# A change to a kernel

A Trainium2 kernel in raw Bass. Each change is traced through the code before it is run; then its result is given, and at the end why.

## The inputs

From the reference program:

~~~python
D_MODEL = 1024
BATCH = 1
SEQ = 512
DEPTH = 1
CHUNK = 64
CONV_WIDTH = 512
CONV_KERNEL = 31
RWKV_WIDTH = 512
RWKV_HEAD = 64
RWKV_HEADS = RWKV_WIDTH // RWKV_HEAD
LORA_W = 64
LORA_A = 64
LORA_G = 128
N_EXPERTS = 64
TOP_K = 8
N_GROUPS = 8
TOPK_GROUPS = 4
D_EXPERT = 256
D_SHARED = 256
ROUTED_SCALE = 2.5
EXPERT_BLOCK = 256
RMS_EPS = 1e-6
LN_EPS = 1e-5
GN_EPS = 64e-5
COL_CONV = 2 * CONV_WIDTH
COL_RWKV = 3 * RWKV_WIDTH + LORA_W + LORA_A + LORA_G
COL_GATE = 2 * D_MODEL
D_IN = COL_CONV + COL_RWKV + COL_GATE
kernel_name = 'hybrid_conv_rwkv7_moe_stream_encoder'
_drawn_inputs = setup_inputs
def setup_inputs(seed: int = 0) -> dict:
    key = jax.random.key(seed)
    keys = jax.random.split(key, 40)
    counter = [0]
    def nk():
        k = keys[counter[0]]
        counter[0] += 1
        return k
    def nrm(shape, scale):
        return jax.random.normal(nk(), shape, jnp.float32) * scale
    def gain(shape):
        return 1.0 + nrm(shape, 0.05)
    L, D, CW, RW = DEPTH, D_MODEL, CONV_WIDTH, RWKV_WIDTH
    return {
        'x': nrm((BATCH, SEQ, D), 1.0),
        'c': nrm((BATCH, D), 1.0),
        'w_ada': nrm((L, D, 6 * D), 0.5 * D ** -0.5),
        'b_ada': nrm((L, 6 * D), 0.02),
        'norm_mix_pre': gain((L, D)),
        'norm_mix_post': gain((L, D)),
        'norm_ffn_pre': gain((L, D)),
        'norm_ffn_post': gain((L, D)),
        'w_in': nrm((L, D, D_IN), D ** -0.5),
        'mu_shift': jax.random.uniform(nk(), (L, COL_RWKV), jnp.float32),
        'conv_w': nrm((L, CONV_KERNEL, CW), CONV_KERNEL ** -0.5),
        'conv_b': nrm((L, CW), 0.02),
        'conv_ln_g': gain((L, CW)),
        'conv_ln_b': nrm((L, CW), 0.02),
        'p_conv': nrm((L, CW, D), CW ** -0.5),
        'w0': nrm((L, RW), 1.0) - 1.5,
        'w2': nrm((L, LORA_W, RW), LORA_W ** -0.5),
        'a0': nrm((L, RW), 0.5),
        'a2': nrm((L, LORA_A, RW), 0.5 * LORA_A ** -0.5),
        'g2': nrm((L, LORA_G, RW), LORA_G ** -0.5),
        'k_k': 0.85 + nrm((L, RW), 0.05),
        'k_a': gain((L, RW)),
        'r_k': nrm((L, RWKV_HEADS, RWKV_HEAD), 0.1),
        'gn_g': gain((L, RW)),
        'gn_b': nrm((L, RW), 0.02),
        'p_rwkv': nrm((L, RW, D), RW ** -0.5),
        'w_o': nrm((L, D, D), D ** -0.5),
        'w_router': nrm((L, D, N_EXPERTS), D ** -0.5),
        'b_router': nrm((L, N_EXPERTS), 0.01),
        'we_gate': nrm((L, N_EXPERTS, D, D_EXPERT), D ** -0.5),
        'we_up': nrm((L, N_EXPERTS, D, D_EXPERT), D ** -0.5),
        'we_down': nrm((L, N_EXPERTS, D_EXPERT, D), D_EXPERT ** -0.5),
        'ws_gate': nrm((L, D, D_SHARED), D ** -0.5),
        'ws_up': nrm((L, D, D_SHARED), D ** -0.5),
        'ws_down': nrm((L, D_SHARED, D), D_SHARED ** -0.5),
    }
def setup_inputs(seed=0):
    import zlib
    import numpy as np
    out = dict(_drawn_inputs(seed))
    spreads = {}
    factors = {'norm_ffn_post': 4.123, 'conv_b': 2.874, 'conv_ln_b': 3.646, 'k_k': 3.247, 'gn_b': 5.184}
    for name, (base, spread) in spreads.items():
        noise = np.random.default_rng([zlib.crc32(name.encode()), seed]).standard_normal(out[name].shape)
        drawn = base * np.exp(spread * noise) if base else spread * noise
        out[name] = __import__('jax').numpy.asarray(drawn.astype(out[name].dtype))
    for name, factor in factors.items():
        out[name] = (out[name] * factor).astype(out[name].dtype)
    return out
~~~

## The kernel

This version passes the check below. Parts that the changes do not touch are left out, as marked.

~~~python
from contextlib import ExitStack
import concourse.bass as bass
from concourse import mybir
F32 = mybir.dt.float32
F32R = mybir.dt.float32r
BF16 = mybir.dt.bfloat16
I32 = mybir.dt.int32
U32 = mybir.dt.uint32
ALU = mybir.AluOpType
ACT = mybir.ActivationFunctionType
AX = mybir.AxisListType
P = 128
D = 1024
S = 512
KD = D // P
NT = S // P
# ... lines 17 to 20 left out
HEADS, HD = 8, 64
# ... lines 22 to 25 left out
NE, NG, PER, TOPK, TOPG = 64, 8, 8, 8, 4
DE = 256
SCALE = 2.5
RMS_EPS, LN_EPS, GN_EPS = 1e-6, 1e-5, 64e-5
DECAY = float(0.6065306597126334)
N = 512
class Link:
    def __init__(self, engine, semaphore):
        self.engine, self.semaphore, self.count = engine, semaphore, 0
    def sign(self, instruction):
        self.count += 1
        instruction.then_inc(self.semaphore, 1)
        return self.count
    def wait(self, count=None):
        self.engine.wait_ge(self.semaphore, self.count if count is None else count)
    def __call__(self, instruction):
        self.sign(instruction)
        self.wait()
class Memory:
    def __init__(self, nc, stack):
        self.nc, self.stack, self.semaphores = nc, stack, []
    def sb(self, name, shape, dtype=F32):
        return self.stack.enter_context(self.nc.sbuf_tensor(name, shape, dtype))
    def bank(self, name, shape=None):
        return self.stack.enter_context(self.nc.psum_tensor(name, shape or [P, N], F32))
    def sem(self, name):
        self.semaphores.append(self.nc.alloc_semaphore(name=name))
        return self.semaphores[-1]
# ... lines 54 to 85 left out
FIRST = 4
DIRECT = 2
# ... lines 88 to 94 left out
def project(nc, w, keep, mix):
    with ExitStack() as stack:
# ... lines 97 to 100 left out
            x = mf.sb("x1", [P, NT, D])
# ... lines 102 to 114 left out
        mean_sq = m.sb("mean_sq", [P, NT])
        rstd = m.sb("rstd1", [P, NT])
        sums = m.sb("sums1", [P, NT])
# ... lines 118 to 126 left out
        s_sq, s_rstd = m.sem("p1_squares"), m.sem("p1_rstd")
# ... lines 128 to 138 left out
        s_v, s_a = m.sem("p1_vector_chain"), m.sem("p1_scalar_chain")
        s_glu = m.sem("p1_glu")
        block = stack.enter_context(nc.Block())
# ... lines 142 to 147 left out
        for _, width in IN_SLICES:
# ... lines 149 to 166 left out
        def _(sp):
            sp.dma_start(crow[:, :], w["c"][0].rearrange("(r n) -> r n", n=P)).then_inc(s_crow, 16)
            sp.dma_start(wide[0:ADA, :], w["b_ada"][0].rearrange("(r n) -> r n", n=N)).then_inc(s_wide, 16)
            for g, name in enumerate(GAINS):
                sp.dma_start(wide[ADA + 2 * g:ADA + 2 * g + 2, :],
                              w[name][0].rearrange("(r n) -> r n", n=N)).then_inc(s_wide, 16)
            sp.dma_start(x[:, :, :], w["x"][0].rearrange("(t p) d -> p t d", p=P)).then_inc(s_x, 16)
            for n, (kind, i) in enumerate(STREAM):
                if n >= RING1:
                    free_wait(sp, STREAM[n - RING1])
                if kind == "ada":
                    at, width, source = i * N, N, w["w_ada"][0]
                else:
                    (at, width), source = IN_SLICES[i], w["w_in"][0]
                sp.dma_start(ring[:, n % RING1, :, 0:width],
                             source[:, at:at + width].rearrange("(k p) n -> p k n", p=P)).then_inc(
                                 s_slot[n % RING1], 16)
        @block.gpsimd
        def _(pool):
            pool.memset(keep.ident[:, :], 0.0).then_inc(s_const, 1)
            pool.memset(keep.ones[:, :], 1.0).then_inc(s_const, 1)
            pool.memset(keep.power[:, :], -0.5).then_inc(s_const, 1)
            pool.memset(upad[:, :, 0:CK - 1], 0.0).then_inc(s_const, 1)
            pool.wait_ge(s_const, 4)
            pool.affine_select(out=keep.ident[:, :], in_=keep.ident[:, :], compare_op=ALU.not_equal, fill=1.0,
                               base=0, pattern=[[-1, P]], channel_multiplier=1).then_inc(s_const, 1)
            pool.wait_ge(s_sq, 1)
            pool.tensor_tensor(rstd[:, :], mean_sq[:, :], keep.power[:, 0:NT], ALU.pow).then_inc(s_rstd, 1)
            for b in range(len(Z_TILES) // 2):
                pool.wait_ge(s_whi, b + 1)
                pool.tensor_tensor(pair(ring_lo, b), pair(ring, b), exact(w_hi[:, b % 2, :, :]), ALU.subtract).then_inc(s_wlo, 1)
        @block.scalar
        def _(act):
# ... lines 200 to 210 left out
            for t in range(NT):
                sq = act.activation(hT[:, 2 * t:2 * t + 2, :], x[:, t, :].rearrange("p (a b) -> p a b", b=S), ACT.Square, accum_out=sums[:, t:t + 1])
# ... lines 213 to 218 left out
            def gain_copy(i):
                if has_gain(i):
                    act.wait_ge(s_gain, gains_to(i) + 1)
                    act.activation(keep.mod[:, i * N:i * N + N], pg[:, :], ACT.Copy).then_inc(s_adag, 1)
            for i in range(FIRST):
                gain_copy(i)
                for k in range(2 * i, 2 * i + 2):
                    act.wait_ge(s_ht, k + 1)
                    act.activation(hT[:, k, :], pt[k % 2][:, :], ACT.Copy).then_inc(s_hA, 1)
            def split(b):
# ... lines 229 to 231 left out
                act.activation(w_hi[:, b % 2, :, :], pair(ring, b), ACT.Copy).then_inc(s_whi, 1)
            split(0)
            act.wait_ge(s_colV, 1)
            for k in range(KD):
                act.activation(h_hi[:, k, :], hT[:, k, :], ACT.Identity, scale=modcol[:, KD + k:KD + k + 1],
                               bias=modcol[:, k:k + 1]).then_inc(s_hhi, 1)
            split(1)
            act.wait_ge(s_vec, 2)
            for n, (s, t) in enumerate(Z_TILES):
# ... lines 241 to 243 left out
                if kind == "rwkv":
                    act.activation(mix.zr[:, i, :], z[:, :], ACT.Copy,
                                   scale=keep.one_minus_mu[:, i:i + 1]).then_inc(s_zA, 1)
                elif kind == "value":
                    act.activation(upad[:, i, CK - 1:], z[:, :], ACT.Copy).then_inc(s_zA, 1)
# ... lines 249 to 261 left out
        def _(pe):
            pe.wait_ge(s_const, 5)
            pe.wait_ge(s_crow, 16)
            pe.transpose(pg[:, 0:KD], crow[:, :], keep.ident[0:KD, 0:KD]).then_inc(s_cT, 1)
# ... lines 266 to 314 left out
            pe.transpose(pt[0][:, P:P + N_TAP], trows[:, :], keep.ident[0:N_TAP, 0:N_TAP]).then_inc(s_vecT, 1)
# ... lines 316 to 321 left out
            for n, (s, t) in enumerate(Z_TILES):
# ... lines 323 to 331 left out
                cs = slice(n % 2 * P, n % 2 * P + P)
# ... lines 333 to 346 left out
        def _(dve):
# ... lines 348 to 351 left out
            for t in range(1, NT, 2):
                nc.vector.tensor_scalar(x[:, t, :], x[:, t, :], rstd[:, t:t + 1], None, ALU.mult).then_inc(s_xV, 1)
            dve.wait_ge(s_silu, 1)
            def ada_partial(i):
# ... lines 356 to 359 left out
                first = DIRECT if i < FIRST else 0
# ... lines 361 to 401 left out
            def conv_taps(first, end):
                for product in range(first, end):
# ... lines 404 to 409 left out
                    else:
                        link.wait(done[r])
# ... lines 412 to 434 left out
def rwkv(nc, w, keep, mix):
    with ExitStack() as stack:
# ... lines 437 to 458 left out
        X, XT = m.sb("X", [P, HEADS, P]), m.sb("XT", [P, HEADS, P])
# ... lines 460 to 465 left out
        bank = [m.bank(f"b{i}") for i in range(8)]
# ... lines 467 to 484 left out
        s_cm, s_cmV, s_cd, s_csq = (m.sem(f"p2_conv_{n}") for n in ("sums", "mean", "centred", "squared"))
# ... lines 486 to 488 left out
        s_v, s_a, s_g = m.sem("p2_vector_chain"), m.sem("p2_scalar_chain"), m.sem("p2_pool_chain")
        s_tokp, s_tok = m.sem("p2_tok_turned"), m.sem("p2_tok_ready")
        s_pair, s_pairV = m.sem("p2_pair_products"), m.sem("p2_pair_masked")
# ... lines 492 to 499 left out
        block = stack.enter_context(nc.Block())
# ... lines 501 to 513 left out
        def _(sp):
            sp.dma_start(loras[0:LORA_W, :], w["w2"][0]).then_inc(s_w, 16)
            sp.dma_start(loras[LORA_W:P, :], w["a2"][0]).then_inc(s_w, 16)
            sp.dma_start(g2[:, :], w["g2"][0]).then_inc(s_w, 16)
        @block.gpsimd
        def _(pool):
# ... lines 520 to 524 left out
            link.wait()
# ... lines 526 to 537 left out
            for c in range(NT):
                for u in range(4):
                    heads, _ = unit(u)
# ... lines 541 to 552 left out
        def _(act):
# ... lines 554 to 556 left out
            for j, (dst, bias) in enumerate(((sg, "w0"), (aB, "a0"), (gate_r, None))):
                for r in range(RT_):
                    act.wait_ge(s_lora, RT_ * j + r + 1)
                    if bias:
                        act.activation(dst[:, r, :], bank[r][:, :], ACT.Sigmoid, bias=vcol(bias, r)).then_inc(s_loraA, 1)
                    else:
                        act.activation(dst[:, r, :], bank[r][:, :], ACT.Copy).then_inc(s_loraA, 1)
                if j == 0:
                    for r in range(RT_):
                        act.wait_ge(s_kk, r + 1)
                        act.activation(bonus[:, r, :], A[:, r, :], ACT.Square).then_inc(s_kksq, 1)
# ... lines 568 to 570 left out
            for r in range(RT_):
                link.wait(r + 1)
                act.activation(bonus[:, r, :], bonus[:, r, :], ACT.Exp, scale=-0.5).then_inc(s_kkroot, 1)
            for r in range(RT_):
                act.wait_ge(s_cc, r + 1)
                if r == 0:
                    act.activation(mid_e[:, :, :], mid[:, :, :], ACT.Exp, scale=-DECAY).then_inc(s_mid, 1)
                act.activation(ep[:, r, :], cum[:, r, :], ACT.Exp, scale=-DECAY).then_inc(s_e1, 1)
                act.activation(sg[:, r, :], sg[:, r, :], ACT.Exp, scale=-DECAY).then_inc(s_e3, 1)
                act.wait_ge(s_e1, r + 1)
                act.activation(cum[:, r, :], cum[:, r, :], ACT.Exp, scale=DECAY).then_inc(s_e2, 1)
            def tokens(c, i):
# ... lines 583 to 585 left out
                act.activation(tok[:, c % 2, i, :], bank[(6, 7, 6)[i]][:, :], ACT.Copy).then_inc(s_tok, 1)
            def conv_root():
                act.wait_ge(s_cvarV, 1)
                count = link.sign(act.activation(conv_stat[:, :], conv_stat[:, :], ACT.Ln))
                link.wait(count)
                act.activation(conv_stat[:, :], conv_stat[:, :], ACT.Exp, scale=-0.5).then_inc(s_croot, 1)
            for i in range(3):
                tokens(0, i)
            for c in range(NT):
                for lv in range(STEPS):
                    for g in range(2):
# ... lines 597 to 600 left out
                        act.activation(Z[:, lv % 2, 4 * g:4 * g + 4, :], bank[g][:, :].rearrange("p (h t) -> p h t", h=4),
                                       ACT.Copy).then_inc(s_zA, 1)
                        if lv == 0 and g == 0:
# ... lines 604 to 608 left out
                            for q in range(2):
                                act.activation(G[:, q, :, :], bank[6 + q][:, 0:RT_ * HD].rearrange("p (r v) -> p r v", r=RT_),
                                               ACT.Copy).then_inc(s_GA, 1)
                    if c == 0 and 1 <= lv <= RT_:
                        act.wait_ge(s_cd, lv)
                        act.activation(conv_tmp[:, lv - 1, :], co[:, lv - 1, :], ACT.Square).then_inc(s_csq, 1)
                    elif c == 2 and lv < RT_:
                        act.wait_ge(s_cn, lv + 1)
                        act.wait_ge(s_cvar, 1)
                        act.activation(conv_tmp[:, lv, :], co[:, lv, :], ACT.Sigmoid, bias=vcol("conv_ln_b", lv),
                                       scale=vcol("conv_ln_g", lv)).then_inc(s_csig, 1)
# ... lines 620 to 623 left out
                for q in range(2):
                    act.activation(zr[HD * q:HD * q + HD, 0:4, c * P:(c + 1) * P],
                                   bank[2 + q][HD * q:HD * q + HD, :].rearrange("p (r t) -> p r t", r=RT_),
                                   ACT.Copy).then_inc(s_YA, 1)
# ... lines 628 to 630 left out
        def _(pe):
# ... lines 632 to 677 left out
            for c in range(NT):
                ts = slice(c * P, (c + 1) * P)
                B_tok, K_tok, V_tok = (tok[:, c % 2, i, :] for i in range(3))
                for u in range(4):
                    _, q = unit(u)
# ... lines 683 to 700 left out
                    mm.then_inc(s_pair, 1)
                for lv in range(STEPS):
                    n = c * STEPS + lv
                    for g in range(2):
# ... lines 705 to 711 left out
                        for h in range(4 * g, 4 * g + 4):
                            cs = slice((h % 4) * P, (h % 4 + 1) * P)
# ... lines 714 to 717 left out
                    for g in range(2):
# ... lines 719 to 724 left out
                        for h in range(4 * g, 4 * g + 4):
                            cs = slice((h % 4) * P, (h % 4 + 1) * P)
# ... lines 727 to 739 left out
                if c < LAST_C:
                    for r in range(RT_):
                        cs = slice(r * P, (r + 1) * P)
# ... lines 743 to 761 left out
        def _(dve):
# ... lines 763 to 788 left out
            for r in range(RT_):
                link.wait(done[r])
                done[r] = link.sign(V.tensor_copy(mid[:, r, :], cum[:, r, P // 2 - 1::P]))
            for r in range(RT_):
                link.wait(done[r])
                chunks = cum[:, r, :].rearrange("p (c t) -> p c t", c=NT)
                done[r] = link.sign(V.tensor_tensor(chunks, chunks, wide(mid[:, r, :].unsqueeze(2), [P, NT, P]), ALU.subtract))
            for r in range(RT_):
                link.wait(done[r])
# ... lines 798 to 805 left out
            for r in range(RT_):
                link.wait(done[r])
# ... lines 808 to 812 left out
            for r in range(RT_):
                link.wait(done[r])
                done[r] = link.sign(V.tensor_tensor(aB[:, r, :], aB[:, r, :], A[:, r, :], ALU.mult))
            for r in range(RT_):
                link.wait(done[r])
                V.scalar_tensor_tensor(out=bonus[:, r, :], in0=k_[:, r, :], scalar=vcol("r_k", r), in1=r_[:, r, :],
                                       op0=ALU.mult, op1=ALU.mult).then_inc(s_rk, 1)
            link.wait()
# ... lines 821 to 830 left out
            link.wait()
# ... lines 832 to 835 left out
            for c in range(NT):
                for u in range(4):
                    heads, q = unit(u)
                    dve.wait_ge(s_pair, 4 * c + u + 1)
# ... lines 840 to 844 left out
                    first = link.sign(V.tensor_tensor(X[:, heads, :], bank[4 + q][:, 0:2 * P].rearrange("p (h t) -> p h t", h=2),
                                                      wide(low1[:, :].unsqueeze(1), [P, 2, P]), ALU.mult))
                    second = link.sign(V.tensor_tensor(XT[:, heads, :], products[:, :, 0:P], wide(masks[:, 0:1, :], [P, 2, P]),
# ... lines 848 to 851 left out
                    link.wait(first)
                    V.tensor_tensor(X[:, heads, :], X[:, heads, :], one, ALU.add).then_inc(s_x2, 1)
                    link.wait(second)
# ... lines 855 to 896 left out
                link.wait()
# ... lines 898 to 903 left out
def merge(nc, w, keep, mix):
    with ExitStack() as stack:
# ... lines 906 to 909 left out
        sq = m.sb("sq3", [P, RT_, S])
        stat = m.sb("stat3", [P, S])
        headones = m.sb("headones3", [P, P])
        sums = m.sb("sums3", [P, 2, NT, 2])
        mean_sq, rstd = m.sb("mean_sq3", [P, 2, NT]), m.sb("rstd3", [P, 2, NT])
        bank = [m.bank(f"c{i}") for i in range(8)]
        co, y, gates, vec = mix.co, mix.zr[:, 0:4, :], mix.gates, keep.vec
        s_pc, s_pr, s_wo, s_x = (m.sem(f"p3_{n}_in") for n in ("p_conv", "p_rwkv", "w_o", "x"))
# ... lines 918 to 920 left out
        s_sq = m.sem("p3_squared")
# ... lines 922 to 924 left out
        s_y = m.sem("p3_rwkv_out")
        s_p = m.sem("p3_projected")
        s_pV = m.sem("p3_projected_taken")
        s_o = m.sem("p3_out_projected")
        s_oA = m.sem("p3_out_squares")
        s_r = m.sem("p3_rstd")
# ... lines 931 to 933 left out
        s_st = m.sem("p3_stored")
        s_v, s_a = m.sem("p3_vector_chain"), m.sem("p3_scalar_chain")
        block = stack.enter_context(nc.Block())
# ... lines 937 to 941 left out
        def _(sp):
            sp.dma_start(p_conv[:, :, :], w["p_conv"][0].rearrange("(k p) n -> p k n", p=P)).then_inc(s_pc, 16)
            sp.dma_start(p_rwkv[:, :, :], w["p_rwkv"][0].rearrange("(k p) n -> p k n", p=P)).then_inc(s_pr, 16)
            sp.dma_start(w_o[:, :, :], w["w_o"][0].rearrange("(k p) n -> p k n", p=P)).then_inc(s_wo, 16)
            sp.dma_start(x[:, :, :], w["x"][0].rearrange("(t p) d -> p t d", p=P)).then_inc(s_x, 16)
            for t in range(NT):
                sp.wait_ge(s_x1, t + 1)
                sp.dma_start(keep.x1_dram[t * P:(t + 1) * P, :], x[:, t, :]).then_inc(s_st, 16)
            for t in range(NT):
                sp.wait_ge(s_h2, t + 1)
                sp.dma_start(keep.h2_dram[t * P:(t + 1) * P, :], h2(t)).then_inc(s_st, 16)
            sp.wait_ge(s_st, 16 * 2 * NT)
        @block.gpsimd
        def _(pool):
            pool.memset(headones[:, :], 0.0).then_inc(s_g, 1)
            for q in range(2):
                pool.wait_ge(s_g, 1 + q)
                pool.memset(headones[HD * q:HD * q + HD, HD * q:HD * q + HD], 1.0).then_inc(s_g, 1)
            pool.wait_ge(s_g, 3)
            for j in range(2 * NT):
                kind, t = j % 2, j // 2
                pool.wait_ge(s_oA, j + 1)
                pool.tensor_tensor(rstd[:, kind, t:t + 1], mean_sq[:, kind, t:t + 1], keep.power[:, 0:1],
                                   ALU.pow).then_inc(s_r, 1)
        @block.scalar
        def _(act):
            link = Link(act, s_a)
            for r in range(RT_):
                act.wait_ge(s_d, r + 1)
                act.activation(sq[:, r, :], y[:, r, :], ACT.Square).then_inc(s_sq, 1)
# ... lines 972 to 975 left out
            for r in range(RT_):
                link.wait(logs[r])
                act.activation(sq[:, r, :], sq[:, r, :], ACT.Exp, scale=-0.5).then_inc(s_root, 1)
            for t in range(NT):
                act.wait_ge(s_o, 2 * t + 2)
                for half in range(2):
                    act.wait_ge(s_y, RT_)
                    if t or half:
                        link.wait()
                    link.sign(act.activation(stat[:, :], bank[(2 * t + half) % 4][:, :], ACT.Square,
                                             accum_out=sums[:, 0, t, half:half + 1]))
                link.wait()
                link(act.activation(mean_sq[:, 0, t:t + 1], sums[:, 0, t, 0:1], ACT.Identity, bias=sums[:, 0, t, 1:2]))
                act.activation(mean_sq[:, 0, t:t + 1], mean_sq[:, 0, t:t + 1], ACT.Copy, scale=1.0 / D,
                               bias=RMS_EPS).then_inc(s_oA, 1)
                act.wait_ge(s_x1, t + 1)
                for half in range(2):
                    link.sign(act.activation(stat[:, :], x[:, t, half * N:half * N + N], ACT.Square,
                                             accum_out=sums[:, 1, t, half:half + 1]))
                    link.wait()
                link(act.activation(mean_sq[:, 1, t:t + 1], sums[:, 1, t, 0:1], ACT.Identity, bias=sums[:, 1, t, 1:2]))
                act.activation(mean_sq[:, 1, t:t + 1], mean_sq[:, 1, t:t + 1], ACT.Copy, scale=1.0 / D,
                               bias=RMS_EPS).then_inc(s_oA, 1)
        @block.tensor
        def _(pe):
# ... lines 1001 to 1003 left out
            def square_sums():
                for r in range(RT_):
                    pe.wait_ge(s_sq, r + 1)
                    pe.matmul(bank[r][:, :], headones[:, :], sq[:, r, :], start=True, stop=True).then_inc(s_var, 1)
            for j, (p_w, src, s_in, s_ready) in enumerate(((p_conv, co, s_pc, None), (p_rwkv, y, s_pr, s_y))):
                pe.wait_ge(s_in, 16)
# ... lines 1010 to 1024 left out
            for t in range(NT):
                for half in range(2):
# ... lines 1027 to 1031 left out
                    mm.then_inc(s_o, 1)
        @block.vector
        def _(dve):
# ... lines 1035 to 1040 left out
            def gate_product(n):
                dve.wait_ge(s_p, n + 1)
                gated = V.tensor_tensor(gates[:, n, :], gates[:, n, :], bank[5 + n % 3][:, :], ALU.mult)
                if n < KD:
                    gated.then_inc(s_pV, 1)
# ... lines 1046 to 1049 left out
            for r in range(RT_):
                dve.wait_ge(s_var, r + 1)
                V.tensor_scalar(sq[:, r, :], bank[r][:, :], HD * GN_EPS, None, ALU.add).then_inc(s_varV, 1)
                if r < 3:
                    gate_product(r)
            for r in range(RT_):
# ... lines 1056 to 1060 left out
                V.tensor_tensor(y[:, r, :], y[:, r, :], mix.gate_r[:, r, :], ALU.mult).then_inc(s_y, 1)
# ... lines 1062 to 1066 left out
            for t in range(NT):
                dve.wait_ge(s_r, 2 * t + 1)
                gt, g2row, shift = keep.mod[:, 2 * D:3 * D], keep.mod[:, 4 * D:5 * D], keep.mod[:, 3 * D:4 * D]
                for half in range(2):
                    cs = slice(half * N, half * N + N)
                    link.sign(V.scalar_tensor_tensor(out=h2(t)[:, cs], in0=bank[(2 * t + half) % 4][:, :],
                                                     scalar=rstd[:, 0, t:t + 1], in1=gt[:, cs], op0=ALU.mult, op1=ALU.mult))
                link.wait()
                V.tensor_tensor(x[:, t, :], x[:, t, :], h2(t), ALU.add).then_inc(s_x1, 1)
                dve.wait_ge(s_r, 2 * t + 2)
# ... lines 1077 to 1081 left out
NO_TOKEN, NO_ROW = 8 * S, 16 * S * TOPK
BIG = 1e30
def route(nc, w, keep, moe):
    with ExitStack() as stack:
        m = Memory(nc, stack)
        spare = [0]
        def old(*shape):
# ... lines 1089 to 1092 left out
            assert spare[0] <= 5 * D
# ... lines 1094 to 1105 left out
        wsd, wr, g8 = old(2, D), old(KD, NE), old(NT, NG, 8)
        scores, biased, sel, gated, left, rank, resets = (old(NT, NE) for _ in range(7))
# ... lines 1108 to 1114 left out
        colf, before = m.sb("colf4", [P, P]), m.sb("before", [P, P])
        cnt, more, ends, done_, part = (old(NE) for _ in range(5))
        bf = m.sb("bf", [P, 4])
        bank = [m.bank(f"d{i}") for i in range(8)]
        s_h, s_wr, s_ws = [m.sem(f"p4_h2_{t}_in") for t in range(NT)], m.sem("p4_router_in"), m.sem("p4_shared_in")
# ... lines 1120 to 1127 left out
        s_v = m.sem("p4_vector_chain")
        block = stack.enter_context(nc.Block())
        @block.sync
        def _(sp):
            for t in range(NT):
                sp.dma_start(h2[:, t, :], keep.h2_dram[t * P:(t + 1) * P, :]).then_inc(s_h[t], 16)
            sp.dma_start(wr[:, :, :], w["w_router"][0].rearrange("(k p) n -> p k n", p=P)).then_inc(s_wr, 16)
            sp.dma_start(br[:, :], w["b_router"][0].rearrange("(a n) -> a n", a=1).to_broadcast([P, NE])).then_inc(s_wr, 16)
            for j, name in enumerate(("ws_gate", "ws_up")):
                sp.dma_start(ws[:, j, :, :], w[name][0].rearrange("(k p) n -> p k n", p=P)).then_inc(s_ws, 16)
            sp.dma_start(wsd[:, :, :], w["ws_down"][0].rearrange("(k p) n -> p k n", p=P)).then_inc(s_ws, 16)
            for b in range(moe.RING):
                moe.load(sp, b, b)
        @block.gpsimd
        def _(pool):
            pool.iota(toki[:, :], [[P, NT]], base=0, channel_multiplier=1).then_inc(s_io, 1)
            pool.iota(pi[:, :], [[0, 1]], base=0, channel_multiplier=1).then_inc(s_io, 1)
            pool.iota(iota_i[:, :], [[1, S]], base=0, channel_multiplier=0).then_inc(s_io, 1)
            pool.memset(resets[:, :, :], 1.0).then_inc(s_io, 1)
            pool.memset(moe.offsets[:, 0:1], float(NO_TOKEN)).then_inc(s_io, 1)
            pool.memset(moe.offsets[:, 1:2], float(NO_ROW)).then_inc(s_io, 1)
            pool.wait_ge(s_io, 6)
            pool.memset(resets[:, :, 0:1], 0.0).then_inc(s_io, 1)
        @block.scalar
        def _(act):
            for t in range(NT):
                act.wait_ge(s_t, 2 * t + 1)
                act.activation(h2T[:, 0:4, t * P:(t + 1) * P], bank[0][:, :].rearrange("p (k s) -> p k s", k=4),
                               ACT.Copy).then_inc(s_tA, 1)
            act.wait_ge(s_lg, 1)
            act.activation(scores[:, :, :], bank[2][:, 0:NT * NE].rearrange("p (t e) -> p t e", t=NT),
                           ACT.Sigmoid).then_inc(s_sc, 1)
            def sigmoid(t):
                act.wait_ge(s_s, t + 1)
                if t >= 2:
                    act.wait_ge(s_sV, t - 1)
                act.activation(sig[:, t % 2, :], bank[4 + t % 2][:, 0:DE], ACT.Sigmoid).then_inc(s_sA, 1)
            sigmoid(0)
            for t in range(NT):
                if t < NT - 1:
                    sigmoid(t + 1)
                act.wait_ge(s_ht, t + 1)
                if t >= 2:
                    act.wait_ge(s_dn, t - 1)
                act.activation(hT[:, t % 2, :, :], bank[3][:, 0:2 * P].rearrange("p (k s) -> p k s", k=2),
                               ACT.Copy).then_inc(s_htA, 1)
                act.wait_ge(s_dn, t + 1)
                for half in range(2):
                    act.activation(moe.shared[:, t, half * N:half * N + N], bank[6 + half][:, :], ACT.Copy).then_inc(s_dnA, 1)
        @block.tensor
        def _(pe):
            for t in range(NT):
                pe.wait_ge(s_h[t], 16)
                for half in range(2):
                    if t:
                        pe.wait_ge((s_tA, s_tV)[half], t)
                    for k in range(4):
                        c0 = (half * 4 + k) * P
                        mm = pe.transpose(bank[half][:, k * P:(k + 1) * P], h2[:, t, c0:c0 + P], keep.ident[:, :])
# ... lines 1187 to 1203 left out
            def shared_down(t):
# ... lines 1205 to 1207 left out
                for k in range(2):
                    mm = pe.transpose(bank[3][:, k * P:(k + 1) * P], gu[:, t % 2, k * P:(k + 1) * P], keep.ident[:, :])
# ... lines 1210 to 1213 left out
                for half in range(2):
                    for k in range(2):
                        mm = pe.matmul(bank[6 + half][:, :], hT[:, t % 2, k, :], wsd[:, k, half * N:half * N + N],
# ... lines 1217 to 1238 left out
            for j in range(2):
                mm = pe.matmul(bank[2][0:1, j * P:(j + 1) * P], bf[:, j:j + 1], keep.ident[:, :], start=True, stop=True)
            mm.then_inc(s_blkp, 1)
        @block.vector
        def _(dve):
            link = Link(dve, s_v)
# ... lines 1245 to 1258 left out
            link.sign(V.tensor_scalar(tokf[:, 2, :], tokf[:, 0, :], float(TOPK), float(-NO_ROW), ALU.mult, ALU.add))
# ... lines 1260 to 1270 left out
            link.wait()
# ... lines 1272 to 1274 left out
            link.wait()
# ... lines 1276 to 1280 left out
            link.wait()
# ... lines 1282 to 1287 left out
            link.wait()
            for t in range(NT):
                link.sign(V.max(top8[:, t, :], biased[:, t, :]))
            link.wait()
# ... lines 1292 to 1294 left out
            link.wait()
            V.tensor_tensor(sel[:, :, :], left[:, :, :], biased[:, :, :], ALU.is_lt).then_inc(s_sel, 1)
            dve.wait_ge(s_sel, 1)
            link(V.tensor_tensor(gated[:, :, :], scores[:, :, :], sel[:, :, :], ALU.mult))
            link(V.tensor_reduce(total[:, :], gated[:, :, :], AX.X, ALU.add))
            hidden(2)
            link(V.reciprocal(over[:, :], total[:, :]))
            for t in range(NT):
                link.sign(V.tensor_scalar(values[:, t * NE:(t + 1) * NE, 0], gated[:, t, :], over[:, t:t + 1], SCALE, ALU.mult, ALU.mult))
# ... lines 1304 to 1309 left out
            link.wait()
            whole, parts = values[:, :, :], moe.parts[:, :, :, :, :].rearrange("p t e v j -> p (t e) v j")
            for j in range(3):
                link(V.tensor_copy(parts[:, :, :, j], whole))
                if j < 2:
                    link(V.tensor_tensor(whole, whole, parts[:, :, :, j], ALU.subtract))
# ... lines 1316 to 1329 left out
            link(V.tensor_reduce(bf[:, 2:3], done_[:, :], AX.X, ALU.add))
            link(V.tensor_reduce(bf[:, 3:4], part[:, :], AX.X, ALU.add))
# ... lines 1332 to 1343 left out
def plan_experts(nc, m, w, keep, moe):
    moe.RING = 4
    moe.ring = m.sb("expert_ring", [P, moe.RING, 3 * KD * DE])
    moe.place = m.sb("place", [P, NT, NE])
    moe.parts = m.sb("table_parts", [P, NT, NE, 3, 3], BF16)
    moe.iota = m.sb("iota", [P, S])
    moe.xg = m.sb("xg", [P, 4, D])
    moe.blocks = m.sb("blocks", [1, 2, P], I32)
    moe.n_blocks = m.sb("n_blocks", [1, 1], I32)
    moe.offsets = m.sb("offsets", [P, 2])
    moe.s_ring = [m.sem(f"expert_slot{i}_in") for i in range(moe.RING)]
    moe.rows = nc.dram_tensor("expert_rows", (S * TOPK, D), F32, kind="Internal").ap()
# ... lines 1356 to 1363 left out
    moe.load = load
def experts(nc, w, keep, moe):
    with ExitStack() as stack:
# ... lines 1367 to 1378 left out
        y = m.sb("y5", [P, 4, D])
# ... lines 1380 to 1382 left out
        py = [m.bank(f"py{i}") for i in range(2)]
# ... lines 1384 to 1387 left out
        s_sum = m.sem("p5_numbers_whole")
# ... lines 1389 to 1395 left out
        s_y, s_yA, s_yV = m.sem("p5_down"), m.sem("p5_y_by_scalar"), m.sem("p5_y_by_vector")
        s_x1 = m.sem("p5_x1_in")
        s_out = [m.sem(f"p5_scattered{i}") for i in range(4)]
        block = stack.enter_context(nc.Block())
        MAIN = NE - 4
        STEPS = (MAXB + 3) // 4 * 4
        def steps(engine, stages, last=None):
            most = max(lead for lead, _ in stages)
# ... lines 1404 to 1433 left out
        @block.sync
        def _(sp):
            with sp.Fori(1, NE // RING) as turn:
                for u in range(RING):
                    sp.wait_ge(s_y, RING * turn + (u - RING + 1))
                    moe.load(sp, RING * turn + u, u)
            count = sp.value_load(moe.n_blocks[0:1, 0:1], min_val=NE, max_val=MAXB)
            with sp.Fori(NE // RING, STEPS // RING) as turn:
                with sp.If(RING * turn < count):
                    for u in range(RING):
                        with sp.If(RING * turn + u < count):
                            sp.wait_ge(s_y, RING * turn + (u - RING + 1))
                            expert = sp.value_load(moe.blocks[0:1, 0, bass.ds(RING * turn + u, 1)], min_val=0, max_val=NE - 1)
                            moe.load(sp, expert, u)
            sp.dma_start(moe.x1[:, :, :], keep.x1_dram.rearrange("(t p) d -> p t d", p=P)).then_inc(s_x1, 16)
            sp.wait_ge(s_x1, 16)
        @block.gpsimd
        def _(pool):
            last_token, last_row = pool.to_reg(S - 1), pool.to_reg(S * TOPK - 1)
            def carry_wait(semaphore, b, place):
                taken(pool, semaphore, b, 1)
                nc.gpsimd.tensor_tensor(carrier[0:1, place:place + 1], moe.offsets[0:1, 0:1], moe.offsets[0:1, 0:1],
                                        ALU.add).then_inc(semaphore, 1)
            def gather(b, u, first):
                pool.wait_ge(s_num, b + 1)
                taken(pool, s_x, b, 4)
                carry_wait(s_gather, b, 0)
                pool.indirect_dma_start(moe.xg[:, u % 4, :], None, keep.h2_dram,
                                        bass.IndirectOffsetOnAxis(tokens[:, u % 4, 0:1], 0),
                                        bounds_check=last_token, oob_is_err=False).then_inc(s_xg[u % 4], 16)
            def scatter(b, u, first):
                pool.wait_ge(s_rows, b + 1)
                pool.wait_ge(s_yA, b + 1)
                pool.wait_ge(s_yV, b + 1)
                carry_wait(s_scatter, b, 1)
                pool.indirect_dma_start(moe.rows, bass.IndirectOffsetOnAxis(row_ids[:, u % 4, 0:1], 0), y[:, u % 4, :], None,
                                        bounds_check=last_row, oob_is_err=False).then_inc(s_out[u % 4], 16)
            steps(pool, [(4, gather), (0, scatter)], lambda b, u: slot_done(pool, s_out, b, u, 16))
        @block.scalar
        def _(act):
            def sigmoid(b, u, first):
                act.wait_ge(s_pg, b + 1)
                taken(act, s_hid, b, 2)
                act.activation(sig[:, u % 2, :], pg[:, :], ACT.Sigmoid).then_inc(s_sig, 1)
            def xT_half(b, u, first):
                act.wait_ge(s_x, b + 1)
                taken(act, s_gu, b, 2)
                act.activation(xT[:, u % 2, 0:4, :], px[0][:, :].rearrange("p (k s) -> p k s", k=4), ACT.Copy).then_inc(s_xA, 1)
            def hiddenT(b, u, first):
                act.wait_ge(s_h, b + 1)
                taken(act, s_y, b, 2)
                act.activation(hT[:, u % 2, :, :], ph[:, 0:2 * P].rearrange("p (k s) -> p k s", k=2), ACT.Copy).then_inc(s_hA, 1)
            def y_half(b, u, first):
                act.wait_ge(s_y, b + 1)
                left(act, b, u)
                act.activation(y[:, u % 4, 0:N], py[0][:, :], ACT.Copy).then_inc(s_yA, 1)
            steps(act, [(1, sigmoid), (0, hiddenT), (2, xT_half), (0, y_half)])
        @block.tensor
        def _(pe):
            def gate_up(j):
                bank, read, done = ((pg, s_t, s_pg), (pu, s_hid, s_gu))[j]
                def code(b, u, first):
# ... lines 1496 to 1505 left out
            def turn_x(b, u, first):
# ... lines 1507 to 1509 left out
                rows = moe.xg[:, u % 4, :].rearrange("p (d k) -> p k d", k=KD)
                for k in range(KD):
                    mm = pe.transpose(px[k // 4][:, (k % 4) * P:(k % 4 + 1) * P], rows[:, k, :], keep.ident[:, :])
                mm.then_inc(s_x, 1)
            def turn_hidden(b, u, first):
                pe.wait_ge(s_hid, b + 1)
                taken(pe, s_hA, b, 1)
                rows = hid[:, u % 2, :].rearrange("p (d k) -> p k d", k=2)
                for k in range(2):
                    mm = pe.transpose(ph[:, k * P:(k + 1) * P], rows[:, k, :], keep.ident[:, :])
                mm.then_inc(s_h, 1)
            def numbers(b, u, first):
# ... lines 1522 to 1526 left out
            def down(b, u, first):
# ... lines 1528 to 1531 left out
                for half in range(2):
                    for k in range(2):
                        mm = pe.matmul(py[half][:, :], hT[:, u % 2, k, :], weights[:, k, half * N:half * N + N],
                                       start=(k == 0), stop=(k == 1))
                mm.then_inc(s_y, 1)
            steps(pe, [(1, gate_up(0)), (0, turn_hidden), (1, gate_up(1)), (2, turn_x), (4, numbers), (0, down)])
        @block.vector
        def _(dve):
            V = nc.vector
            def silu(b, u, first):
# ... lines 1542 to 1544 left out
            def hidden(b, u, first):
# ... lines 1546 to 1549 left out
            def xT_half(b, u, first):
                dve.wait_ge(s_x, b + 1)
                taken(dve, s_gu, b, 2)
                V.tensor_copy(xT[:, u % 2, 4:8, :], px[1][:, :].rearrange("p (k s) -> p k s", k=4)).then_inc(s_xV, 1)
            def numbers(b, u, first):
                dve.wait_ge(s_id, b + 1)
                taken(dve, s_x, b, 4)
                V.tensor_reduce(number[:, u % 4, :], pid[:, 0:9].rearrange("p (v j) -> p v j", j=3), AX.X, ALU.add).then_inc(s_sum, 1)
                dve.wait_ge(s_sum, b + 1)
                V.tensor_tensor(tokens[:, u % 4, :], number[:, u % 4, 1:2], moe.offsets[:, 0:1], ALU.add).then_inc(s_num, 1)
            def row_numbers(b, u, first):
                dve.wait_ge(s_num, b + 1)
                left(dve, b, u)
                V.tensor_tensor(row_ids[:, u % 4, :], number[:, u % 4, 2:3], moe.offsets[:, 1:2], ALU.add).then_inc(s_rows, 1)
            def places(b, u, first):
                expert, start = b, 0
                if not first:
                    expert = dve.value_load(moe.blocks[0:1, 0, bass.ds(b, 1)], min_val=0, max_val=NE - 1)
                    start = dve.value_load(moe.blocks[0:1, 1, bass.ds(b, 1)], min_val=0, max_val=S - P)
                taken(dve, s_id, b, 2)
                V.tensor_copy(place[:, u % 2, :].unsqueeze(2), moe.place[:, :, bass.ds(expert, 1)]).then_inc(s_col, 1)
                V.tensor_copy(column[:, u % 2, :, :].unsqueeze(2),
                              moe.parts[:, :, bass.ds(expert, 1), :, :].rearrange("p t e v j -> p t e (v j)"))
                dve.wait_ge(s_col, b + 1)
                for t in range(NT):
                    last = V.tensor_scalar(hot[:, u % 2, t, :], moe.iota[:, bass.ds(start, P)], place[:, u % 2, t:t + 1], None,
                                           ALU.is_equal)
                last.then_inc(s_hot, 1)
            def y_half(b, u, first):
                dve.wait_ge(s_y, b + 1)
                left(dve, b, u)
                V.tensor_copy(y[:, u % 4, N:2 * N], py[1][:, :]).then_inc(s_yV, 1)
            steps(dve, [(1, silu), (4, places), (1, hidden), (2, xT_half), (4, numbers), (1, row_numbers), (0, y_half)])
# ... lines 1583 to 1643 stand in the diff
    with ExitStack() as stack:
        m = Memory(nc, stack)
        keep = Names()
        keep.mod = m.sb("mod", [P, 6 * D])
        keep.ident = m.sb("ident", [P, P])
        keep.ones = m.sb("ones", [P, P])
        keep.power = m.sb("power", [P, 8])
        keep.vec = m.sb("vec", [P, N_VEC])
        keep.one_minus_mu = m.sb("one_minus_mu", [P, NZ_RWKV])
        keep.silu_c = m.sb("silu_c", [P, KD])
        keep.x1_dram = nc.dram_tensor("x1_rows", (S, D), F32, kind="Internal").ap()
        keep.h2_dram = nc.dram_tensor("h2_rows", (S, D), F32, kind="Internal").ap()
        with ExitStack() as mix_stack:
            mm = Memory(nc, mix_stack)
            mix = Names()
            mix.gates = mm.sb("gates", [P, NZ_GATE, S])
            mix.zr = mm.sb("zr", [P, NZ_RWKV, S])
            mix.co = mm.sb("co", [P, RT_, S])
            mix.taps = mm.sb("taps", [P, N_TAP])
            project(nc, w, keep, mix)
            mix.gate_r = mm.sb("gate_r", [P, RT_, S])
            mix.bonus = mm.sb("bonus", [P, RT_, S])
            rwkv(nc, w, keep, mix)
            merge(nc, w, keep, mix)
        moe = Names()
        moe.shared = m.sb("shared", [P, NT, D])
        moe.x1 = keep.mod[:, 0:4 * D].rearrange("p (t d) -> p t d", t=NT)
        with ExitStack() as moe_stack:
            me = Memory(nc, moe_stack)
            plan_experts(nc, me, w, keep, moe)
            route(nc, w, keep, moe)
            experts(nc, w, keep, moe)
# ... lines 1676 to 1680 left out
def kernel(**inputs):
# ... lines 1682 to 1690 left out
    out = nc.dram_tensor("out_rows", (1, S, D), F32, kind="ExternalOutput").ap()
# ... lines 1692 to 1694 left out
~~~

## The check

Each version is built for the chip and then run in the instruction-level simulator with its race detector on. The run must end, and the outputs must be finite and agree with the reference within bounds. A version can fail by a data race, a semaphore race, a deadlock, NaN or inf, wrong values, a read of memory that it has not written, or a refusal by the build. The simulator fills memory that was never written with NaN and refuses most reads of bytes that still belong to an earlier tile. The race detector takes semaphore waits and drains, with what follows from them, as order. Queue order serves between TensorE's matmuls and transposes, except in the row-tile case below; on another engine it does not order a compute instruction's write after an earlier compute instruction's read, whatever the distance. It also counts as data races, when nothing orders them, two engines on one PSUM bank and 32-partition quadrant, reads included; two matmuls from different row tiles of one tiling mode into one bank and quadrant; and two Pool instructions in which different Q7 cores both read or both write the same 16 partitions, the cores being counted from each operand's start partition. A wait on an engine's compute instruction covers its earlier compute instructions. Most reads of SBUF or PSUM bytes last written under another tensor's name are refused, padding included.

## Change 1, to the kernel above

~~~diff
--- before.py
+++ after.py
@@ -1583,61 +1583,110 @@
 def combine(nc, w, keep, moe, out):
     with ExitStack() as stack:
         m = Memory(nc, stack)
-        rows = m.sb("rows6", [P, 4, TOPK, N])
+        H = TOPK // 2
+        rows = m.sb("rows6", [P, NT, TOPK, D])
         x1 = moe.x1
-        y = m.sb("y6", [P, 2, D])
-        sq = m.sb("sq6", [P, D])
-        sums, mean_sq, rstd = m.sb("sums6", [P, NT]), m.sb("mean_sq6", [P, NT]), m.sb("rstd6", [P, NT])
-        s_red, s_y, s_sq, s_r, s_o, s_st = (m.sem(f"p6_{n}") for n in ("reduced", "y", "squares", "rstd", "out", "stored"))
-        s_v, s_a = m.sem("p6_vector_chain"), m.sem("p6_scalar_chain")
-        s_in = [m.sem(f"p6_rows{i}_in") for i in range(4)]
+        y, scaled = m.sb("y6", [P, NT, D]), m.sb("scaled6", [P, NT, D])
+        sq = m.sb("sq6", [P, 2, N])
+        first, second = m.sb("first_half6", [P, NT, 2]), m.sb("second_half6", [P, NT])
+        whole, rstd = m.sb("whole6", [P, NT]), m.sb("rstd6", [P, NT])
+        bank = [m.bank(f"e{i}") for i in range(2 * NT)]
+        s_pe_in = [m.sem(f"p6_tensor_rows{t}_in") for t in range(NT + 1)]
+        s_dve_in = [m.sem(f"p6_vector_rows{t}_in") for t in range(NT + 1)]
+        s_sum = m.sem("p6_tensor_sum")
+        s_pair, s_tree = m.sem("p6_pairs"), m.sem("p6_tree")
+        s_y, s_gt = m.sem("p6_y"), m.sem("p6_y_gated")
+        s_half, s_whole, s_r = m.sem("p6_half_squares"), m.sem("p6_squares"), m.sem("p6_rstd")
+        s_o, s_st = m.sem("p6_out"), m.sem("p6_stored")
+        s_a = m.sem("p6_scalar_chain")
         block = stack.enter_context(nc.Block())
         expert_rows = moe.rows.rearrange("(t p j) d -> t p j d", p=P, j=TOPK)
+        LAST = NT - 1
+        def cols(half):
+            return slice(half * N, half * N + N)
         @block.sync
         def _(sp):
-            for n in range(2 * NT):
-                t, half = n // 2, n % 2
-                if n >= 4:
-                    sp.wait_ge(s_red, n - 3)
-                sp.dma_start(rows[:, n % 4, :, :], expert_rows[t][:, :, half * N:half * N + N]).then_inc(s_in[n % 4], 16)
-            for t in range(NT):
-                sp.wait_ge(s_o, t + 1)
-                sp.dma_start(out[0, t * P:(t + 1) * P, :], x1[:, t, :]).then_inc(s_st, 16)
-            sp.wait_ge(s_st, 16 * NT)
+            for t in range(LAST):
+                sp.dma_start(rows[:, t, 0:H, :], expert_rows[t][:, 0:H, :]).then_inc(s_pe_in[t], 16)
+                sp.dma_start(rows[:, t, H:TOPK, :], expert_rows[t][:, H:TOPK, :]).then_inc(s_dve_in[t], 16)
+            for half in range(2):
+                sp.dma_start(rows[:, LAST, 0:H, cols(half)], expert_rows[LAST][:, 0:H, cols(half)]).then_inc(s_pe_in[LAST + half], 16)
+                sp.dma_start(rows[:, LAST, H:TOPK, cols(half)],
+                             expert_rows[LAST][:, H:TOPK, cols(half)]).then_inc(s_dve_in[LAST + half], 16)
+            for t in range(NT):
+                for half in range(2):
+                    sp.wait_ge(s_o, 2 * t + half + 1)
+                    sp.dma_start(out[0, t * P:(t + 1) * P, cols(half)], x1[:, t, cols(half)]).then_inc(s_st, 16)
+            sp.wait_ge(s_st, 16 * 2 * NT)
+        @block.tensor
+        def _(pe):
+            for t in range(NT):
+                for half in range(2):
+                    pe.matmul(bank[2 * t + half][:, :], keep.ident[:, :], moe.shared[:, t, cols(half)], start=True, stop=False)
+                    pe.wait_ge(s_pe_in[t + half if t == LAST else t], 16)
+                    for j in range(H):
+                        mm = pe.matmul(bank[2 * t + half][:, :], keep.ident[:, :], rows[:, t, j, cols(half)],
+                                       start=False, stop=(j == H - 1))
+                    mm.then_inc(s_sum, 1)
         @block.gpsimd
         def _(pool):
             for t in range(NT):
-                pool.wait_ge(s_sq, t + 1)
-                pool.tensor_tensor(rstd[:, t:t + 1], mean_sq[:, t:t + 1], keep.power[:, 0:1], ALU.pow).then_inc(s_r, 1)
+                pool.wait_ge(s_whole, t + 1)
+                pool.tensor_tensor(rstd[:, t:t + 1], whole[:, t:t + 1], keep.power[:, 0:1], ALU.pow).then_inc(s_r, 1)
         @block.scalar
         def _(act):
             link = Link(act, s_a)
             for t in range(NT):
-                act.wait_ge(s_y, t + 1)
-                link(act.activation(sq[:, :], y[:, t % 2, :], ACT.Square, accum_out=sums[:, t:t + 1]))
-                act.activation(mean_sq[:, t:t + 1], sums[:, t:t + 1], ACT.Copy, scale=1.0 / D, bias=RMS_EPS).then_inc(s_sq, 1)
+                act.wait_ge(s_y, 2 * t + 1)
+                if t:
+                    link.wait()
+                act.activation(sq[:, 0, :], y[:, t, cols(0)], ACT.Square, accum_out=first[:, t, 0:1]).then_inc(s_half, 1)
+                act.wait_ge(s_half, t + 1)
+                link.sign(act.activation(first[:, t, 1:2], first[:, t, 0:1], ACT.Copy, bias=D * RMS_EPS))
+                act.wait_ge(s_y, 2 * t + 2)
+                link(act.activation(sq[:, 1, :], y[:, t, cols(1)], ACT.Square, accum_out=second[:, t:t + 1]))
+                act.activation(whole[:, t:t + 1], second[:, t:t + 1], ACT.Identity, bias=first[:, t, 1:2]).then_inc(s_whole, 1)
         @block.vector
         def _(dve):
-            link = Link(dve, s_v)
             V = nc.vector
             gt = keep.mod[:, 5 * D:6 * D]
+            trees = [0, 0]
+            def tree(t, cs):
+                V.tensor_tensor(rows[:, t, H:H + 2, cs], rows[:, t, H:H + 2, cs], rows[:, t, H + 2:TOPK, cs],
+                                ALU.add).then_inc(s_pair, 1)
+                trees[0] += 1
+                dve.wait_ge(s_pair, trees[0])
+                V.tensor_tensor(rows[:, t, H, cs], rows[:, t, H, cs], rows[:, t, H + 1, cs], ALU.add).then_inc(s_tree, 1)
+                trees[1] += 1
+            def add(t, half):
+                dve.wait_ge(s_tree, trees[1])
+                dve.wait_ge(s_sum, 2 * t + half + 1)
+                V.tensor_tensor(y[:, t, cols(half)], rows[:, t, H, cols(half)], bank[2 * t + half][:, :], ALU.add).then_inc(s_y, 1)
+            def gated(t, half):
+                dve.wait_ge(s_y, 2 * t + half + 1)
+                V.scalar_tensor_tensor(out=scaled[:, t, cols(half)], in0=y[:, t, cols(half)], scalar=D ** 0.5, in1=gt[:, cols(half)],
+                                       op0=ALU.mult, op1=ALU.mult).then_inc(s_gt, 1)
             def finish(t):
                 dve.wait_ge(s_r, t + 1)
-                link(V.scalar_tensor_tensor(out=y[:, t % 2, :], in0=y[:, t % 2, :], scalar=rstd[:, t:t + 1], in1=gt,
-                                            op0=ALU.mult, op1=ALU.mult))
-                V.tensor_tensor(x1[:, t, :], x1[:, t, :], y[:, t % 2, :], ALU.add).then_inc(s_o, 1)
-            for t in range(NT):
-                if t >= 2:
-                    dve.wait_ge(s_o, t - 1)
-                for n in (2 * t, 2 * t + 1):
-                    dve.wait_ge(s_in[n % 4], 16 * (n // 4 + 1))
-                    V.tensor_reduce(y[:, t % 2, n % 2 * N:(n % 2 + 1) * N], rows[:, n % 4, :, :].rearrange("p j d -> p d j"),
-                                    AX.X, ALU.add).then_inc(s_red, 1)
-                dve.wait_ge(s_red, 2 * t + 2)
-                V.tensor_tensor(y[:, t % 2, :], y[:, t % 2, :], moe.shared[:, t, :], ALU.add).then_inc(s_y, 1)
-                if t:
-                    finish(t - 1)
-            finish(NT - 1)
+                for half in range(2):
+                    dve.wait_ge(s_gt, 2 * t + half + 1)
+                    V.scalar_tensor_tensor(out=x1[:, t, cols(half)], in0=scaled[:, t, cols(half)], scalar=rstd[:, t:t + 1],
+                                           in1=x1[:, t, cols(half)], op0=ALU.mult, op1=ALU.add).then_inc(s_o, 1)
+            for t in range(LAST):
+                dve.wait_ge(s_dve_in[t], 16)
+                tree(t, slice(0, D))
+                for half in range(2):
+                    add(t, half)
+                for half in range(2):
+                    gated(t, half)
+                finish(t)
+            for half in range(2):
+                dve.wait_ge(s_dve_in[LAST + half], 16)
+                tree(LAST, cols(half))
+                add(LAST, half)
+            for half in range(2):
+                gated(LAST, half)
+            finish(LAST)
 class Names:
     pass
 def layer(nc, w, out):
~~~

### Trace

**Step 1. The diff, hunk by hunk.**
- `H = TOPK // 2` = 4. `rows6` goes from [P,4,8,512] to [P,4,8,1024].
- `y6` becomes [P,4,1024], and `scaled6` [P,4,1024] is new. `sq6` becomes [P,2,512]. `first_half6`, `second_half6` and `whole6` replace `sums6` and `mean_sq6`.
- PSUM: eight banks `e0..e7` are new.
- Semaphores: five `s_pe_in`, five `s_dve_in` and eleven others. `s_red`, `s_sq`, `s_v` and `s_in` go.
- Sync: loads are split by row halves j 0..3 and 4..7, and for t = 3 by column half too. There are eight stores.
- Tensor: new stream summing `moe.shared` and rows 0..3 through `keep.ident`.
- Pool: `pow` now reads `whole`.
- Scalar: squares by column half. Vector: pair tree, add, gate, finish.

**Step 2. SBUF space, in bytes per partition.** `rows6` 4·8·1024·4 = 131072. `y6` 16384, `scaled6` 16384, `sq6` 4096. Small tensors 32 + 16 + 16 + 16 = 80. Sum 168016. `keep`: mod 24576, ident 512, ones 512, power 32, silu_c 32, and one_minus_mu 1792/128 = 14 columns, 56. Sum 25720 plus 4·N_VEC. `moe.shared` is 16384. The total is 210120 + 4·N_VEC. The Trainium skill's SBUF page gives about 208 KiB usable, so about 2,700 bytes remain for `vec` and padding. N_VEC is left out; it would need about 700 columns to overflow, while the 512-wide vectors take 4 columns each. Some tens of columns are plausible.

Could `moe_stack` still be open at `combine`? The call is left out. With `expert_ring` (4·3·2048·4 = 98304) and `xg` (16384) still held, the old version would need 98304 + 16384 + 65536 + 8192 + 4096 + 25720 + 16384 = 234616, above the limit. The passing version must call it after the stack closes. The sum fits, closely.

**Step 3. PSUM.** Eight [P,512] F32 tensors are 2 KiB each, all 16 KiB. `experts` opens its banks in its own `ExitStack`, which has ended. Fits exactly.

**Step 4. Loads against their waits.** For t = 0,1,2, `s_pe_in[t]` and `s_dve_in[t]` each get one DMA of 16. For t = 3 the indices are `LAST + half` = 3, 4. PE waits `s_pe_in[t + half if t == LAST else t]`: 0,0,1,1,2,2,3,4. DVE waits `s_dve_in[0..2]`, then 3 and 4. Each input semaphore has exactly one DMA, so no partial counts mix. No slot is reused, so the removed `s_red` wait guards nothing now.

**Step 5. The PE sums.** For (t, half) the bank is 2t + half: 0 first, 3 in the middle, 7 last. The first matmul has `start=True` and writes all 512 columns and 128 partitions. The four following have `start=False`, and the last has `stop=True`. The zero region is that one bank, which holds no other group. Both operands are F32 in SBUF, output is 512 columns: legal. Ident transposed times the data gives shared + rows 0..3.

Is `moe.shared` written before the first matmul, which waits on nothing? `route` writes it in an earlier block under the same name, and `experts` runs between; the old DVE code read it here too, behind only `s_red`, which said nothing about `shared`. `keep.ident` was written in `project` and persists. The block boundary is what orders these reads.

**Step 6. DVE tree.** At t = 0, the first add writes rows 4,5 from 4,5 and 6,7, then `s_pair` = 1. `trees[0]` = 1 and the wait is for 1. The second add puts 4 + 5 into row 4, `s_tree` = 1. `add(0,0)` waits `s_tree` ≥ 1 and `s_sum` ≥ 1. At t = 2 the counts are 3. At LAST, half 0 gives 4 and half 1 gives 5; columns 0..511 and 512..1023 are disjoint. Inputs and output of the in-place adds coincide exactly. Rows 4..7 are never touched by PE. Total 4 + 4 rows + shared, each once.

Could DVE read a bank PE is writing? `s_sum` reaches 2t + half + 1 only when the group of that bank ends, and PE then writes only higher banks. Matmuls complete in order by the skill's tensor page. At half = 1, t = 3, the wait is 8, of 8 increments. No conflict. The add has just one PSUM input.

**Step 7. y, gate, finish.** `s_y` runs 1..8 in the order (t,half), including the LAST loop, where `add(3,0)` gives 7 and `add(3,1)` gives 8. `gated` waits 2t + half + 1, then `s_gt` runs likewise. `finish` waits `s_r` ≥ t + 1 and each `s_gt`. Neither `y` nor `scaled` is overwritten, so ACT reading `y` beside DVE is read against read. `x1` is mod columns 0..4D and `gt` is 5D..6D: disjoint. The in-place `x1` write equals `in1`. Its contents came from a DMA that sync waited out with `s_x1`.

**Step 8. ACT chain.** t = 0: after `s_y` ≥ 1, Square writes `sq[:,0]` and `first[:,0,0]`, `s_half` = 1, waited. Copy writes `first[:,0,1]`, count 1. After `s_y` ≥ 2, Square writes `sq[:,1]` and `second`, count 2, waited at once, which covers the Copy. Identity then reads both. Is the bias column fresh? Count 2 closes it. t = 1: `sq[:,0]` is rewritten, but its former writer was waited through `s_half`. `sq[:,1]` likewise through the link. t = 3: `s_half` 4, link 8. A float bias on Copy and a column bias on Identity both appear in `merge`.

**Step 9. Arithmetic.** `whole` = Σy² + D·eps, to the power -0.5 gives rstd/√D. `scalar=D ** 0.5` is 32 and restores it. Result x1 + y·gt·rstd matches the old formula up to rounding.

**Step 10. Pool, stores, progress.** Pool waits `s_whole` ≥ t + 1 and writes distinct `rstd` columns with the same cores on the same partitions. Stores wait `s_o` 1..8, matching `finish` order. `s_st` is waited only at its full 128, which no partial set reaches. Sync issues all loads before waiting on `s_o`. Of other engines' work, PE waits only on loads, ACT only on `s_y`, and `finish(t)` only on ACT and Pool work fed by adds issued earlier. No cycle.

**Step 11. Semaphore count.** Twelve become twenty-one. How `Memory` recycles semaphores is left out. Against 256 per core, nine more is a small growth, but the total cannot be formed.

**Step 12. Weighing.** No fault was found. The riskiest new access is DVE's read of `bank[2 * t + half]` while PE runs ahead, closed by `dve.wait_ge(s_sum, 2 * t + half + 1)` with one bank per group. The remaining doubt is the SBUF total, about 2.7 KB under the limit before `vec`. The version is expected to pass.

Verdict before the run: it passes the check (chance of passing: 88 in 100).

### Result

The version passed the check. It also gave the right result on a Trainium2 chip.

## Why change 1 passed

A near version failed with a semaphore race:

~~~text
SemaphoreRace: PE (I-7989) waits for semaphore $222 p6_tensor_rows3_in >= 16, which can be met by SP (I-7928) (incremented it to 16) and also by SP (I-7930) (incremented it to 32): on hardware the wait may pass after either.
~~~

From that version to this one (the hunks that bear on the fault; 2 others are left out):

~~~diff
--- before.py
+++ after.py
@@ -1587,11 +1587,11 @@
         rows = m.sb("rows6", [P, NT, TOPK, D])
         x1 = moe.x1
-        y = m.sb("y6", [P, NT, D])
+        y, scaled = m.sb("y6", [P, NT, D]), m.sb("scaled6", [P, NT, D])
         sq = m.sb("sq6", [P, 2, N])
         first, second = m.sb("first_half6", [P, NT, 2]), m.sb("second_half6", [P, NT])
         whole, rstd = m.sb("whole6", [P, NT]), m.sb("rstd6", [P, NT])
         bank = [m.bank(f"e{i}") for i in range(2 * NT)]
-        s_pe_in = [m.sem(f"p6_tensor_rows{t}_in") for t in range(NT)]
-        s_dve_in = [m.sem(f"p6_vector_rows{t}_in") for t in range(NT)]
+        s_pe_in = [m.sem(f"p6_tensor_rows{t}_in") for t in range(NT + 1)]
+        s_dve_in = [m.sem(f"p6_vector_rows{t}_in") for t in range(NT + 1)]
         s_sum = m.sem("p6_tensor_sum")
         s_pair, s_tree = m.sem("p6_pairs"), m.sem("p6_tree")
@@ -1611,7 +1611,7 @@
                 sp.dma_start(rows[:, t, H:TOPK, :], expert_rows[t][:, H:TOPK, :]).then_inc(s_dve_in[t], 16)
             for half in range(2):
-                sp.dma_start(rows[:, LAST, 0:H, cols(half)], expert_rows[LAST][:, 0:H, cols(half)]).then_inc(s_pe_in[LAST], 16)
+                sp.dma_start(rows[:, LAST, 0:H, cols(half)], expert_rows[LAST][:, 0:H, cols(half)]).then_inc(s_pe_in[LAST + half], 16)
                 sp.dma_start(rows[:, LAST, H:TOPK, cols(half)],
-                             expert_rows[LAST][:, H:TOPK, cols(half)]).then_inc(s_dve_in[LAST], 16)
+                             expert_rows[LAST][:, H:TOPK, cols(half)]).then_inc(s_dve_in[LAST + half], 16)
             for t in range(NT):
                 for half in range(2):
@@ -1624,5 +1624,5 @@
                 for half in range(2):
                     pe.matmul(bank[2 * t + half][:, :], keep.ident[:, :], moe.shared[:, t, cols(half)], start=True, stop=False)
-                    pe.wait_ge(s_pe_in[t], 16 * (half + 1) if t == LAST else 16)
+                    pe.wait_ge(s_pe_in[t + half if t == LAST else t], 16)
                     for j in range(H):
                         mm = pe.matmul(bank[2 * t + half][:, :], keep.ident[:, :], rows[:, t, j, cols(half)],
@@ -1683,5 +1682,5 @@
                 finish(t)
             for half in range(2):
-                dve.wait_ge(s_dve_in[LAST], 16 * (half + 1))
+                dve.wait_ge(s_dve_in[LAST + half], 16)
                 tree(LAST, cols(half))
                 add(LAST, half)
~~~

The place most easily broken is the last tile, whose rows 0..3 arrive as two column-half DMAs, both in flight with no wait between them. The last tile's first PE group must read rows 0..3 only when its own half has landed. The passing code gives each half its own semaphore: the DMA signs `s_pe_in[LAST + half]`, and PE runs `pe.wait_ge(s_pe_in[t + half if t == LAST else t], 16)`, so indices 3 and 4 each have one DMA and one full count of 16.

The near version signed both halves on `s_pe_in[LAST]` and waited for `16 * (half + 1)`. Its message names `p6_tensor_rows3_in >= 16`, which I-7928 (to 16) or I-7930 (to 32) can meet; these are the two loads of rows 0..3. The rule is in the message and on the skill's DMA page: DMAs need not complete in issue order, and the engine completions of a later DMA can fill an earlier one's count, so DMAs in flight together need separate semaphores where one is waited for without the other. The second wait, for 32, needed both DMAs and was sound.

`s_dve_in[LAST]` had the same form for rows 4..7. The message does not name it, and it is split likewise. The near version also had no `scaled` tensor; its gating lines are not printed. In the passing code the gate writes `scaled`, so nothing overwrites the `y` that ScalarE reads. No run shows a fault there.

The trace in hindsight. The forecast was right. Step 4 decided it: it lists the indices 0,0,1,1,2,2,3,4 and notes one DMA per input semaphore, "so no partial counts mix", which is exactly the near version's fault. Step 7 closes the other altered place, since neither `y` nor `scaled` is overwritten. The sums recount: 168016 and 210120 bytes, 21 semaphores against 12, `s_sum` 8, link 8, `s_st` 128. Step 2 rested on the unprinted N_VEC and the unprinted call of `combine`, and step 11 on unprinted semaphore handling; the pass settles that space and semaphores suffice. The run on the chip gave the right result, though it does not by itself prove every ordering.

To carry over. When one load is split into several DMAs in flight together, check that each part which is waited for separately has its own semaphore; a wait for 16 on a shared one can be met by the later part.
